# A change to a kernel

A Trainium2 kernel in Tile. Each change is traced through the code before it is run; then its result is given, and at the end why.

## The inputs

From the reference program:

~~~python
D_MODEL = 1024
BATCH = 1
SEQ = 512
DEPTH = 1
EPS = 1e-6
POOL_WINDOWS = (2, 4, 8, 16)
POOL_GROUPS = 4
POOL_WIDTH = D_MODEL // 2
POOL_GROUP_DIM = POOL_WIDTH // POOL_GROUPS
DN_HEADS = 8
DN_HEAD_DIM = 128
DN_WIDTH = DN_HEADS * DN_HEAD_DIM
CONV_WIDTH = 4
CHUNK = 64
PEER_HEADS = 8
N_KEYS = 128
N_EXPERTS = N_KEYS * N_KEYS
PEER_TOPK = 16
PEER_HALF = 128
PEER_QUERY_DIM = 2 * PEER_HALF
PEER_BLOCK = 64
SPLIT_POINTS = (
    POOL_WIDTH,
    POOL_WIDTH + 3 * DN_WIDTH,
    POOL_WIDTH + 4 * DN_WIDTH,
    POOL_WIDTH + 4 * DN_WIDTH + DN_HEADS,
    POOL_WIDTH + 4 * DN_WIDTH + 2 * DN_HEADS,
    POOL_WIDTH + 4 * DN_WIDTH + 2 * DN_HEADS + D_MODEL,
)
IN_COLS = POOL_WIDTH + 4 * DN_WIDTH + 2 * DN_HEADS + 2 * D_MODEL
HEAD_DIM = 64
NSA_HEADS = 8
NSA_KV_HEADS = 2
SWA_HEADS = 8
SWA_KV_HEADS = 2
CMP_BLOCK = 32
CMP_STRIDE = 16
CMP_HIDDEN = 256
SLC_BLOCK = 64
N_SELECT = 16
NSA_WINDOW = 512
SWA_WINDOW = 128
Q_BLOCK = 128
RMS_EPS = 1e-6
NEG = -1e30
def setup_inputs(seed=0):
    out = dict(first_inputs(seed))
    for name, value in second_inputs(seed + 1).items():
        if name != "x":
            out[name + "_2"] = value
    return out
def setup_inputs(seed=0):
    import zlib
    import numpy as np
    out = dict(_drawn_inputs(seed))
    spreads = {}
    factors = {'b_ada_2': 4.03, 'g_post_2': 2.67, 'pe_cmp_k_2': 64.0, 'pe_cmp_v_2': 8.0}
    for name, (base, spread) in spreads.items():
        noise = np.random.default_rng([zlib.crc32(name.encode()), seed]).standard_normal(out[name].shape)
        drawn = base * np.exp(spread * noise) if base else spread * noise
        out[name] = __import__('jax').numpy.asarray(drawn.astype(out[name].dtype))
    for name, factor in factors.items():
        out[name] = (out[name] * factor).astype(out[name].dtype)
    return out
~~~

## The kernel

This version passes the check below. Parts that the changes do not touch are left out, as marked.

~~~python
from contextlib import ExitStack
import numpy as np
import concourse.bass as bass
import concourse.tile as tile
from concourse import mybir
from concourse._compat import with_exitstack
F32 = mybir.dt.float32
F16 = mybir.dt.float16
BF16 = mybir.dt.bfloat16
I32 = mybir.dt.int32
U32 = mybir.dt.uint32
AF = mybir.ActivationFunctionType
ALU = mybir.AluOpType
AX = mybir.AxisListType
PSUM = bass.MemoryType.PSUM
DRAM = bass.MemoryType.DRAM
P = 128
S = 512
D = 1024
KD = 8
NH = 8
NCH = 4
EPS = 1e-6
NEG = -1e30
# ... lines 25 to 30 stand in the diff
for _name, _w in (("mix_norm_w", 8), ("ffn_norm_w", 8), ("final_norm_w", 8), ("g_pre", 8), ("g_post", 8),
                  ("b_ada", 24), ("conv_w", 96), ("pool_scale", 4), ("dn_norm_w", 1), ("a_log", 1),
                  ("dt_bias", 1), ("sinks", 8), ("pe", 64)):
    PC[_name] = (_n, _w)
    _n += _w
NPC = _n
# ... lines 37 to 43 stand in the diff
C2 = {}
_n = 0
for _name, _w in (("dist", 512), ("dist_swa", 256), ("cmp_dist", 4 * 31), ("cmp_valid", 4),
                  ("slope", 8), ("nslope", 8), ("islope", 8), ("qs", 4)):
    C2[_name] = (_n, _w)
    _n += _w
NC2 = _n
def shape_constants():
    p = np.arange(P)
    c1 = np.zeros((P, NC1), np.float32)
    def put(c, t, name, v):
        o, w = t[name]
        v = np.asarray(v, np.float32)
        c[: v.shape[0], o:o + w] = v.reshape(v.shape[0], w)
    put(c1, C1, "ident", np.eye(P))
    put(c1, C1, "ones", np.ones((P, P)))
    put(c1, C1, "mask_u", np.where(p[None, :] >= p[:, None], 0.0, NEG))
    put(c1, C1, "mask_l", np.where(p[None, :] < p[:, None], 0.0, NEG))
    lv = []
    for l in range(7):
        b = 1 << l
        i, j = p[:, None] // b, p[None, :] // b
        lv.append((i % 2 == 1) & (j == i - 1))
    put(c1, C1, "levels", np.stack(lv, 1))
    put(c1, C1, "ecol", np.broadcast_to(np.eye(8)[None], (P, 8, 8)))
# ... lines 69 to 74 stand in the diff
    put(c2, C2, "dist", np.where(dist >= 0, -dist, -1e33))
    v = np.arange(256)[None]
    dist = p[:, None] - (v - 128)
    put(c2, C2, "dist_swa", np.where((dist >= 0) & (dist < 128), -dist, -1e33))
    slopes = 2.0 ** -(np.arange(8) + 1.0)
    t = np.arange(4)[None, :, None] * 128 + p[:, None, None]
    dist = t - (np.arange(31) * 16 + 31)[None, None, :]
    put(c2, C2, "cmp_dist", np.where(dist >= 0, -dist, -1e33).reshape(P, -1))
    put(c2, C2, "cmp_valid", (np.arange(4)[None] * 128 + p[:, None] >= 31))
# ... lines 84 to 96 stand in the diff
K0 = 6.0
URGENT = {"d1": (0, 0), "d": (50, 50), "u": (50, 50)}
R2 = 3
TK = (1.6, 1.2, 1.0)
@with_exitstack
def tile_model(ctx: ExitStack, tc: tile.TileContext, A, out, dbg=None, stop=None):
    nc = tc.nc
    dbg = dbg or {}
    def dump(name, ap):
        if name in dbg:
            nc.sync.dma_start(dbg[name], ap)
    V, G, T = nc.vector, nc.gpsimd, nc.tensor
    act = nc.scalar.activation
    cp = ctx.enter_context(tc.tile_pool(name="consts", bufs=1))
    res = ctx.enter_context(tc.tile_pool(name="resid", bufs=1))
    xp = ctx.enter_context(tc.tile_pool(name="xparts", bufs=1))
    smp = ctx.enter_context(tc.tile_pool(name="small", bufs=2))
    wp = ctx.enter_context(tc.tile_pool(name="wstream", bufs=1))
    banks = {}
    def psum_pools(stack, **sizes):
        banks.clear()
        for name, bufs in sizes.items():
            banks[name] = stack.enter_context(tc.tile_pool(name="ps" + name, bufs=bufs, space=PSUM))
    ps1 = ExitStack()
    psum_pools(ps1, pm=3, pa=4, pt=1)
    drp = ctx.enter_context(tc.tile_pool(name="dram", bufs=1, space=DRAM))
    phase = ExitStack()
    pools = {}
    def slab(name, shape=(P, 512), dt=F32):
        if pools["s"] is None:
            return pools["2"].tile([P, D], F32, tag="ring", name=name, bufs=RING)[:, :512]
        return pools["s"].tile(list(shape), dt, tag="slab", name=name)
    def ptile(name, shape, dt=F32):
        return pools["p"].tile(list(shape), dt, tag="p", name=name)
    def pm(name="pm", shape=(P, 512)):
        return banks["pm"].tile(list(shape), F32, tag="pm", name=name)
    def pa(name="pa", shape=(P, 512)):
        return banks["pa"].tile(list(shape), F32, tag="pa", name=name)
    hT = res.tile([P, KD, S], F32, name="hT")
    for i in range(4):
        nc.sync.dma_start(hT[:, 2 * i:2 * i + 2, :], A["xT"][:, 2 * i:2 * i + 2, :])
    pc = cp.tile([P, NPC], F32, name="pc")
# ... lines 139 to 145 stand in the diff
    def pcol(name):
        o, w = PC[name]
        return pc[:, o:o + w]
    ident = k1("ident")
    ones = k1("ones")
    ecol = k1("ecol").rearrange("p (j m) -> p j m", j=8)
    levels = k1("levels").rearrange("p (l m) -> p l m", l=7)
    epsc = cp.tile([P, 1], F32, name="epsc")
    V.memset(epsc, EPS)
    ones_b = cp.tile([P, P], BF16, name="ones_b")
    V.memset(ones_b, 1.0)
    sel3 = cp.tile([P, 8], BF16, name="sel3")
    V.tensor_copy(sel3, k1("sel3"))
    rows3 = cp.tile([P, S], BF16, name="rows3")
    V.memset(rows3, 0.0)
    rows3g = cp.tile([P, S], BF16, name="rows3g")
    V.memset(rows3g, 0.0)
    def pow2(ss, n, nm):
        sb = smp.tile([P, 8], BF16, tag="ssb", name="ssb", bufs=4)
        V.tensor_copy(sb[:, :n], ss[:, :n])
        q = "pt" if "pt" in banks else "pm"
        ps = banks[q].tile([P, 1], F32, tag=q, name="ps_ss")
        for u in range(n):
            T.matmul(ps, ones_b, sb[:, u:u + 1], start=(u == 0), stop=(u == n - 1))
        mi = smp.tile([P, 1], I32, tag="mi", name="mi", bufs=4)
        V.tensor_scalar(mi, ps.bitcast(I32), 1, 0x7F800000, op0=ALU.logical_shift_right, op1=ALU.bitwise_and)
        sc = smp.tile([P, 2], I32, tag="sc" + nm, name="sc" + nm, bufs=(6 if nm == "w" else 1))
        V.tensor_scalar(sc[:, 0:1], mi, -1.0, float(204 << 23), op0=ALU.mult, op1=ALU.add)
        V.tensor_scalar(sc[:, 1:2], mi, 1.0, float(50 << 23), op0=ALU.mult, op1=ALU.add)
# ... lines 175 to 177 left out
    def plan(key, src, n, kind, group=None, usplit=False):
        place[key] = len(seq)
        seq.append(dict(key=key, src=src, n=n, kind=kind, group=group or key, usplit=usplit))
    plan("ab", A["w_ab"], 320, "split")
    for u in range(26):
        plan(("in", u), A["w_in"][u], 2048, "split")
        if u >= 14:
            plan(("ada", u - 14), A["w_ada"][u - 14], 2048, "raw")
    for u in range(2):
        plan(("pool_up", u), A["w_pool_up"][u], 2048, "split", group="pool_up")
    for u in range(4):
        plan(("dn_up", u), A["w_dn_up"][u], 2048, "split")
    for u in range(4):
        plan(("mix", u), A["w_mix_out"][u], 2048, "split")
    plan("keys", A["keys"], 2048, "raw")
    for u in range(8):
        plan(("q", u), A["w_query"][u], 2048, "split")
    order, fresh = [], list(range(R1, 32))
    for i in range(R1):
        order.append(i)
        while fresh and len(order) * R1 < (i + 1) * 32:
            order.append(fresh.pop(0))
# ... lines 200 to 206 stand in the diff
            events.append(("L", order[i + 2]))
        if i + 1 < 32:
            events.append(("C", order[i + 1]))
        events.append(("U", order[i]))
    for e, g in events:
        if e == "D":
            for u in range(2):
                plan(("d", g, u), A["down"][g * 2 + u], 2048, "split", group=("d", g))
        elif e == "U":
            for u in range(2):
                plan(("u", g, u), A["up"][g * 2 + u], 2048, "split", group=("u", g), usplit=g != order[31])
    for u in range(2):
        plan(("nat", u), A["w_nat"][u], 4 * 408, "split", group="nat")
    for u in range(2):
        plan(("in2", u), A["w_in2"][u], 2048, "split")
    for src in range(2):
        plan(("in2", 2 + src), A["w_in2"][2 + src], 2048, "split")
    for u in range(4, 15):
        plan(("in2", u), A["w_in2"][u], 2048, "split")
    for u in range(2):
        plan(("nsa", u), A["w_o_nsa"][u], 2048, "split")
    for u in range(15, 19):
        plan(("in2", u), A["w_in2"][u], 2048, "split")
    for u in range(2):
        plan(("swa", u), A["w_o_swa"][u], 2048, "split")
    for u in range(4):
        plan(("out", u), A["w_out"][u], 2048, "split")
    members = {}
    for e in seq:
        members.setdefault(e["group"], []).append(e)
    at = {"load": 0, "stat": 0, "split": 0}
# ... lines 238 to 240 left out
    def advance(i, loads=False, split=0):
        while at["load"] <= min(i + LOAD, len(seq) - 1):
# ... lines 243 to 248 left out
        def stat():
# ... lines 250 to 253 left out
            m = members[e["group"]]
            j = m.index(e)
            if j == 0:
                gstat[e["group"]] = smp.tile([P, 4], F32, tag="ss", name="ss", bufs=4)
            junk = wp.tile([P, 2048], BF16, tag="junk", name="junk", bufs=1)
            ss = gstat[e["group"]]
# ... lines 260 to 264 left out
        def split_unit():
            e = seq[at["split"]]
            if e["kind"] != "raw":
                n = e["n"]
                if e["usplit"]:
                    sp = pools["2"].tile([P, 2, 2048], F16, tag="usp", name="usp", bufs=2)
                else:
                    sp = wp.tile([P, 2, 2048], F16, tag="sp", name="sp", bufs=3)
                act(sp[:, 0, :n], e["raw"][:, :n], AF.Copy, scale=e["s"])
                rq["lo"] = V.scalar_tensor_tensor(sp[:, 1, :n], e["raw"][:, :n], e["s"], sp[:, 0, :n],
                                                  op0=ALU.mult, op1=ALU.subtract)
                e["sp"] = sp
            at["split"] += 1
        def ahead(k):
            key = seq[at[k]]["key"]
            name = "d1" if key[0] == "d" and (key[1] < R1 or key[1] in order[1:R2]) else key[0]
            p = URGENT.get(name, (0, 0))[k == "split"]
            return tc.high_priority(p) if p else ExitStack()
        while at["stat"] <= min(i + STAT, len(seq) - 1):
            with ahead("stat"):
                stat()
        while at["split"] <= min(i + (split or SPLIT), len(seq) - 1):
# ... lines 287 to 299 left out
    def descale(e, isx, k=1.0):
        d = smp.tile([P, 1], F32, tag="dsc", name="dsc", bufs=6)
# ... lines 302 to 304 left out
        T.matmul(ps, wh, xh, start=start, stop=False)
        T.matmul(ps, wh, xl, start=False, stop=False)
        T.matmul(ps, wl, xh, start=False, stop=stop)
# ... lines 308 to 311 left out
    def norm_add(nm, x, w=None, eng=V):
        n = x.shape[-1]
        sq = slab("sq")[:, :n]
        act(sq, x, AF.Square, scale=1.0 if w is None else w)
        if "acc" in nm:
            eng.tensor_tensor(nm["acc"], nm["acc"], sq, op=ALU.add)
        else:
            nm["acc"] = sq
    def norm_cols(nm):
        nt = nm["acc"].shape[-1] // P
        ps = pa("ps_n", (P, 4))
# ... lines 323 to 325 left out
    def rstd_cols(v):
        r = smp.tile([P, 4], F32, tag="rstd", name="rstd", bufs=6)[:, 0:v.shape[-1]]
        act(r, v, AF.Sqrt, bias=epsc, scale=1.0 / D)
        V.reciprocal(r, r)
        return r
    def cols_bcast(r):
        nt = r.shape[-1]
        ps = pa("ps_nb")
        for i in range(nt):
            T.matmul(ps[:, i * P:i * P + P], r[:, i:i + 1].to_broadcast([P, P]), ident, start=True, stop=True)
        return ps[:, 0:nt * P]
    def weight_bound(wcol, n, nm):
        jk = smp.tile([P, 16], F32, tag="wbj", name="wbj", bufs=1)
        ss = smp.tile([P, 4], F32, tag="wbs", name="wbs", bufs=1)
        V.scalar_tensor_tensor(jk[:, :n], wcol, 1.0, wcol, op0=ALU.mult, op1=ALU.mult, accum_out=ss[:, 0:1])
        return pow2(ss, 1, nm)
    def norm3_scale(wname, nm):
        w = pcol(wname)
        s, inv = weight_bound(w, 8, nm)
        sx = cp.tile([P, 3], F32, name="sx" + nm)
        V.tensor_scalar(sx[:, 0:1], s, 1.0 / 32.0, None, op0=ALU.mult)
        V.tensor_scalar(sx[:, 1:2], inv, 32.0, None, op0=ALU.mult)
        ws = cp.tile([P, 8], F32, name="ws" + nm)
        V.tensor_scalar(ws, w, sx[:, 0:1], None, op0=ALU.mult)
        return ws, sx[:, 1:2], (s, inv)
    def norm3(nm, sl, ws, each=None, pool=False):
        r = cols_bcast(rstd_cols(norm_cols(nm)))
        for k in range(KD):
            v = slab("nv")[:, :sl.stop - sl.start]
            V.scalar_tensor_tensor(v, xs[k][:, sl], ws[:, k:k + 1], r, op0=ALU.mult, op1=ALU.mult)
            if each is not None:
                each(k, v)
            nc.scalar.copy(xn[k][0][:, sl], v)
            (G if pool and k % 2 else V).tensor_tensor(xn[k][1][:, sl], v, xn[k][0][:, sl], op=ALU.subtract)
    def spread3(rows3, v):
# ... lines 361 to 363 left out
        V.tensor_tensor(t[0:8], v, rows3[0:8], op=ALU.subtract)
        V.tensor_copy(b[0:8], t[0:8])
        V.tensor_copy(rows3[32:40], b[0:8])
        V.tensor_tensor(rows3[64:72], t[0:8], b[0:8], op=ALU.subtract)
    def row_bcast(ps, j):
        T.matmul(ps, sel3[0:96, j:j + 1].to_broadcast([96, P]), rows3[0:96], start=True, stop=True)
    xs = [hT[:, k, :] for k in range(KD)]
    xnp = [xp.tile([P, 2, S], F16, name=f"xn{k}") for k in range(KD)]
    xn = [(t[:, 0], t[:, 1]) for t in xnp]
    HA, HB = slice(0, 256), slice(256, 512)
    pools["s"] = phase.enter_context(tc.tile_pool(name="slab1", bufs=22))
    pools["q"] = phase.enter_context(tc.tile_pool(name="q8", bufs=6))
    q8 = lambda nm, shape=(P, NCH, 4, P), dt=F32: pools["q"].tile(list(shape), dt, tag="q8", name=nm)
    advance(-1, loads=True)
    nrm = {}
    for k in range(KD):
        norm_add(nrm, xs[k])
# ... lines 381 to 388 stand in the diff
            e["dsc"] = descale(e, isx)
        if ct % 2 and ct >= 28:
            modulation(ct // 2 - 14)
        return ps, e["dsc"]
    e = need("ab")
    w = e["sp"][:, :, :320].rearrange("p a (k m) -> p a k m", k=KD)
    ps = pm("ps_ab")
    for k in range(KD):
        mm3(ps[0:40], w[:, 0, k], w[:, 1, k], xn[k][0], xn[k][1], k == 0, k == KD - 1)
    abp = slab("abp")
    act(abp[0:40], ps[0:40], AF.Copy, scale=descale(e, isx)[0:40])
    conv_w = pcol("conv_w").rearrange("p (c j) -> p c j", j=4)
    def conv_silu(ps, dsc, c, o):
        cw = smp.tile([P, 4], F32, tag="cw", name="cw", bufs=4)
# ... lines 403 to 405 left out
        for s in (1, 2, 3):
            V.scalar_tensor_tensor(y[:, s:], ps[:, :S - s], cw[:, 3 - s:4 - s], y[:, s:],
                                   op0=ALU.mult, op1=ALU.add)
        act(o, y.rearrange("p (n m) -> p n m", n=NCH), AF.Silu)
    def delta_gen(half, q4, k4, v4_):
        h0 = half * 4
        st = None
        yield
        for n in range(NCH):
            f4 = lambda t: t[:, n].rearrange("p r m -> p (r m)")
            qn, kn, vn_ = f4(q4), f4(k4), f4(v4_)
            v4 = lambda t: t.rearrange("p (r m) -> p r m", r=4)
            R4 = lambda r: slice(r * P, (r + 1) * P)
            cb = lambda t: t[:, n, h0:h0 + 4, None].to_broadcast([P, 4, P])
            gb = pa("ps_gb")
            for r in range(4):
                T.matmul(gb[:, R4(r)], sel3[0:96, h0 + r:h0 + r + 1].to_broadcast([96, P]),
                         rows3g[0:96, n * P:(n + 1) * P], start=True, stop=True)
            d1, d2 = slab("d1"), slab("d2")
            for r in range(4):
                g1 = gcol[:, n, h0 + r:h0 + r + 1]
                V.scalar_tensor_tensor(d1[:, R4(r)], gb[:, R4(r)], g1, k1("mask_u"), op0=ALU.subtract, op1=ALU.min)
                V.scalar_tensor_tensor(d2[:, R4(r)], gb[:, R4(r)], g1, k1("mask_l"), op0=ALU.subtract, op1=ALU.min,
                                       reverse0=True)
            V.tensor_tensor(kdcol[:, n, h0:h0 + 4], v4(gb)[:, :, P - 1], gcol[:, n, h0:h0 + 4], op=ALU.subtract)
# ... lines 431 to 436 left out
            pk, pq = pa("ps_kk"), pa("ps_kq")
# ... lines 438 to 440 left out
            L = d2
            for r in range(4):
                V.scalar_tensor_tensor(L[:, R4(r)], pk[:, R4(r)], bcol[:, n, h0 + r:h0 + r + 1], d2[:, R4(r)],
# ... lines 444 to 447 left out
            pt, pv = pa("ps_kt"), pa("ps_vt")
            for r in range(4):
                T.transpose(pt[:, R4(r)], kn[:, R4(r)], ident)
                T.transpose(pv[:, R4(r)], vn_[:, R4(r)], ident)
# ... lines 452 to 456 left out
            lb = lambda l: levels[:, l, None, :].to_broadcast([P, 4, P])
            Tm, Rm = slab("Tm"), slab("Rm")
            G.tensor_tensor(v4(Tm), v4(L), lb(0), op=ALU.mult)
            G.tensor_tensor(v4(Tm), ident[:, None, :].to_broadcast([P, 4, P]), v4(Tm), op=ALU.subtract)
            yield
            pr = pa("ps_r")
            for r in range(4):
                T.transpose(pr[:, R4(r)], Tm[:, R4(r)], ident)
            nc.scalar.copy(Rm, pr)
            yield
            for l in range(1, 7):
                lm = slab("lm")
                G.tensor_tensor(v4(lm), v4(L), lb(l), op=ALU.mult)
                px = pa("ps_x")
# ... lines 471 to 509 left out
            if n < NCH - 1:
# ... lines 511 to 513 left out
                s2 = slab("st")
# ... lines 515 to 520 left out
                st = s2
# ... lines 522 to 533 left out
        V.scalar_tensor_tensor(ab_[r8], xa_[r8], 0.0, ab_[r8], op0=ALU.max, op1=ALU.add)
# ... lines 535 to 553 left out
        V.tensor_tensor(becol, ecol_g, bcol, op=ALU.mult)
# ... lines 555 to 562 left out
    for half in range(2):
        tl = [q8(part) for part in "qkv"]
        rows = pa("ps_rows")
        for i in range(3):
            for r in range(4):
                ct = half * 12 + i * 4 + r
# ... lines 569 to 583 left out
        V.tensor_scalar(rr[0:8], rr[0:8], k1("qscale")[0:8], None, op0=ALU.mult)
# ... lines 585 to 595 left out
    for _ in range(GJ):
# ... lines 597 to 600 left out
    nc.scalar.dma_start(crow, bass.AP(tensor=A["c"].tensor, offset=A["c"].offset, ap=[[0, P], [1, D]]))
# ... lines 602 to 610 left out
        ps, dsc = in_tile(24 + g)
        steps(1, GT[0])
        t = slab("xa")
        act(t, ps, AF.Copy, scale=dsc)
# ... lines 615 to 620 left out
    def pool_sum(g):
# ... lines 622 to 624 left out
        while sh < win_:
            s2 = slab("psum")
# ... lines 627 to 633 left out
        V.tensor_tensor(t[:, :win_ - 1], s_[:, :win_ - 1], k1("rcount")[:, :win_ - 1], op=ALU.mult)
# ... lines 635 to 637 left out
        ps = pa("ps_pool")
        T.matmul(ps, pwt[:, g, :], pds[g], start=True, stop=True)
        o = pds[g]
        act(o, ps, AF.Copy, scale=pcol("pool_scale")[:, g:g + 1])
# ... lines 642 to 645 left out
        act(hi, v, AF.Copy, scale=s)
        V.scalar_tensor_tensor(lo, v, s, hi, op0=ALU.mult, op1=ALU.subtract)
    for h in range(NH):
        ps, dsc = in_tile(28 + h)
# ... lines 650 to 672 left out
        ps = pa("ps_rb")
# ... lines 674 to 678 left out
        G.tensor_tensor(z, z, o, op=ALU.mult)
        jk = slab("jk")
        act(jk, z, AF.Square, accum_out=bb_ss[:, j:j + 1])
    gates = []
    for j in range(16):
        ps, dsc = in_tile(36 + j)
# ... lines 685 to 690 left out
        act(t, ps, AF.Sigmoid, scale=dsc)
# ... lines 692 to 768 left out
    dump("merged", gates[11])
    ws2, isx2, (s_w, inv_w) = norm3_scale("ffn_norm_w", "f")
    nrm = [{}, {}]
    dscs = {}
    def mix(u, c, sl):
# ... lines 774 to 777 left out
        ps = pm("ps_mo")[:, :sl.stop - sl.start]
        proj3(ps, e, c, [(a[:, sl], b[:, sl]) for a, b in merged])
        V.scalar_tensor_tensor(o, ps, dscs[u], o, op0=ALU.mult, op1=ALU.add)
# ... lines 781 to 783 left out
    xps = [pa("ps_xr"), pa("ps_xr")]
    def to_rows(k, v):
        T.transpose(xps[k // 4][:, k % 4 * P:k % 4 * P + P], v[:, 0:P], ident)
    for u in range(2):
        for c in range(2):
            mix(u, c, slice(0, S))
# ... lines 790 to 801 left out
    px = phase.enter_context(tc.tile_pool(name="px", bufs=1))
    stage1 = ExitStack()
    s1 = stage1.enter_context(tc.tile_pool(name="stage1", bufs=1))
    pools["s"] = stage1.enter_context(tc.tile_pool(name="slab2", bufs=14))
    keys = raw("keys").rearrange("p (j m) -> p j m", j=16)
    xrow = px.tile([P, D], F32, tag="row", name="xrow")
    for i in range(2):
        act(xrow[:, i * 512:i * 512 + 512], xps[i], AF.Copy, scale=isx2)
    xnd = [(a[:, P:], b[:, P:]) for a, b in xn]
    vi = s1.tile([P, 2048], F32, name="vi")
    val = vi[:, 0:1024].rearrange("p (t f h k) -> p t f h k", t=4, f=2, h=NH)
    idx = vi.bitcast(U32)[:, 1024:2048].rearrange("p (t f h k) -> p t f h k", t=4, f=2, h=NH)
# ... lines 814 to 825 left out
    for j in range(16):
        h, f = divmod(j, 2)
# ... lines 828 to 839 left out
            e["dsc"] = descale(e, isx2)
        qT = slab("pq")
        act(qT, ps, AF.Copy, scale=e["dsc"])
        ps = pa("ps_sc")
        for tt in range(4):
            T.matmul(ps[:, tt * P:(tt + 1) * P], qT[:, tt * P:(tt + 1) * P], keys[:, j, :], start=True, stop=True)
        sc, sc2 = slab("sc"), slab("sc2")
        nc.scalar.copy(sc, ps)
        top16([(sc[:, tt * P:(tt + 1) * P], sc2[:, tt * P:(tt + 1) * P], val[:, tt, f, h], idx[:, tt, f, h])
               for tt in range(4)])
# ... lines 850 to 956 stand in the diff
        t = px.tile([P, 4, TD], F32, tag="gelu", name="gelu", bufs=3)
        gs = None
        for i in range(4):
            e = need(("d", g, i // 2))
            last[0] = place["d", g, i // 2]
            if gs is None:
                gs = descale(e, isx2)
                cs = smp.tile([P, 2], F32, tag="cs", name="cs", bufs=R1 + 4)
                V.tensor_scalar(cs[:, 0:1], e["s"], wk[:, 0:1], None, op0=ALU.mult)
                V.tensor_scalar(cs[:, 1:2], e["inv"], wk[:, 1:2], None, op0=ALU.mult)
                csg[g] = cs
            ps = pm("ps_d")
            proj3(ps[:, :TD], e, i % 2, xnd)
            act(t[:, i, :], ps[:, :TD], AF.Gelu, scale=gs)
            if g >= R1:
                tick(TK[0])
        if g < R1:
            nc.scalar.dma_start(ged[g], t.rearrange("p i t -> p (i t)"))
        else:
            gelu[g] = t
    def load_gelu(g):
        t = px.tile([P, 4, TD], F32, tag="gelu", name="gelu", bufs=3)
# ... lines 979 to 999 stand in the diff
        es = [need(("u", g, u)) for u in range(2)]
        if g not in yds:
            yds[g] = smp.tile([P, 1], F32, tag="yd", name="yd", bufs=3)
            V.tensor_tensor(yds[g], es[0]["inv"], cs[:, 1:2], op=ALU.mult)
        sl = piece or slice(0, TD)
        n = sl.stop - sl.start
        for dt_ in range(KD):
# ... lines 1007 to 1013 stand in the diff
            if nm is not None:
                x = xs[dt_][:, nm[0]]
                norm_add(nm[1], x)
                norm_add(nm[2], x, pcol("final_norm_w")[:, dt_:dt_ + 1], eng=G)
            elif piece is None and dt_ % 2:
                tick(TK[1] if g >= R1 else TK[2])
    LAG = 4
    rows_, ysum = {}, []
    def fetch(s):
        r = pools["2"].tile([P, D], F32, tag="ring", name="ring", bufs=RING)
        src = A["down_rows"] if s < P else A["up"].rearrange("u p (a m) -> (u p a) m", a=2)
        G.indirect_dma_start(out=r, out_offset=None, in_=src,
                             in_offset=bass.IndirectOffsetOnAxis(ap=rowi[:, s // P, s % P:s % P + 1], axis=0))
        rows_[s] = r
    def row_step(s):
        r = rows_.pop(s)
        if s < P:
            jk = pools["2"].tile([P, D], F32, tag="ysum", name="rjunk", bufs=1)
            V.scalar_tensor_tensor(jk, r, 1.0, xrow, op0=ALU.mult, op1=ALU.mult, accum_out=rowu[:, s:s + 1])
            if s == P - 1:
                act(rowu, rowu, AF.Gelu)
                V.tensor_tensor(rowg, rowg, rowu, op=ALU.mult)
            return
        s -= P
        g = rowg[:, s:s + 1]
        if not ysum:
            y = pools["2"].tile([P, D], F32, tag="ysum", name="ysum", bufs=1)
            V.tensor_scalar(y, r, g, None, op0=ALU.mult)
            ysum.append(y)
        else:
            V.scalar_tensor_tensor(ysum[0], r, g, ysum[0], op0=ALU.mult, op1=ALU.add)
    def tick(n):
        rq["t"] += n
        while rq["in"] < LAG:
            fetch(rq["in"])
            rq["in"] += 1
        while rq["out"] < min(int(rq["t"]), 2 * P):
            while rq["in"] <= min(rq["out"] + LAG, 2 * P - 1):
                fetch(rq["in"])
                rq["in"] += 1
            with tc.issue_after(rq["ins" if "ins" in rq else "lo"].ins):
                row_step(rq["out"])
            rq["out"] += 1
    def rows_done():
        tick(1000)
        y = ysum[0]
        for i in range(2):
            ps = pa("ps_yt")
            for j in range(4):
                T.transpose(ps[:, j * P:(j + 1) * P], y[:, (i * 4 + j) * P:(i * 4 + j + 1) * P], ident)
            o = hT[:, i * 4:i * 4 + 4, 0:P]
            V.tensor_tensor(o, o, ps.rearrange("p (j m) -> p j m", j=4), op=ALU.add)
    ev = list(events)
    def early(n=1):
        for _ in range(n):
            if ev[0] == ("D", R1 - 1) or ev[0][1] < R1 and ev[0][0] == "D":
                expert_down(ev.pop(0)[1])
    for op in PLAN.split():
        if op == "D":
# ... lines 1073 to 1080 stand in the diff
    pools["2"] = phase.enter_context(tc.tile_pool(name="stage2", bufs=1))
    pools["s"] = None
    nU = 0
    load_gates(order[0], nc.scalar)
    for e_, g in ev:
        if e_ == "D":
            expert_down(g)
        elif e_ == "L":
            load_gelu(g)
        elif e_ == "C":
            combine(g)
            if nU + 2 < 32:
                load_gates(order[nU + (1 if g == order[0] else 2)])
# ... lines 1094 to 1099 left out
    for sl, pc_ in ((slice(0, 384), slice(0, 256)), (slice(384, 512), slice(256, 384))):
        nm = (sl, {}, {})
        expert_up(order[30], pc_)
        expert_up(order[31], pc_, nm)
# ... lines 1104 to 1106 left out
        t = smp.tile([P, 4], F32, tag="r1b", name="r1b", bufs=2)[:, :n // P]
        V.tensor_tensor(t, r1, r1, op=ALU.mult)
        V.tensor_tensor(t, t, pB, op=ALU.mult)
        r2 = rstd_cols(t)
        V.tensor_tensor(r2, r2, r1, op=ALU.mult)
        t = cols_bcast(r2)
        for k in range(KD):
# ... lines 1114 to 1116 left out
            V.scalar_tensor_tensor(xn[k][1][:, sl], v, gss[:, 8 + k:9 + k], xn[k][0][:, sl],
                                   op0=ALU.add, op1=ALU.subtract)
        x2s.append((sl, r1))
# ... lines 1120 to 1122 left out
    pools["s"] = phase.enter_context(tc.tile_pool(name="slab3", bufs=SL3))
# ... lines 1124 to 1129 left out
    def p2(ct):
        e = need(("in2", ct // 2))
        if ct < 2:
            ps = p01[ct]
        else:
            ps = pm("ps_in2")
            proj3(ps, e, ct % 2, xn)
# ... lines 1137 to 1139 left out
    def tproj(ct, nm, f=AF.Copy, k=None):
        ps, dsc = p2(ct)
        if k is not None:
            d = smp.tile([P, 1], F32, tag="dq", name="dq", bufs=2)
# ... lines 1144 to 1146 left out
        act(t, ps, f, scale=dsc)
# ... lines 1148 to 1155 left out
    for tt in range(4):
        ps = pm("ps_nat")
# ... lines 1158 to 1186 left out
        ps, dsc = p2(src)
# ... lines 1188 to 1233 left out
    def cmp_probs(qt):
# ... lines 1235 to 1242 left out
        for g in range(2):
            g4 = lambda t: t.rearrange("p (r c) -> p r c", r=4)
            V.tensor_tensor(g4(s_[:, g * 124:g * 124 + 124]), g4(pg[g][:, 0:124]),
                            cmp_dist[:, qt, None, :].to_broadcast([P, 4, 31]), op=ALU.add)
        s3 = s_[:, 0:248].rearrange("p (h c) -> p h c", h=NH)
# ... lines 1248 to 1250 left out
        V.tensor_tensor(s3, s3, bc(mx), op=ALU.subtract)
        V.tensor_tensor(s3, s3, bc(k2("slope")), op=ALU.mult)
        act(s_[:, 0:248], s_[:, 0:248], AF.Exp)
        l_ = smp.tile([P, NH], F32, tag="cl", name="cl", bufs=2)
# ... lines 1255 to 1258 left out
        V.tensor_tensor(s3, s3, bc(l_), op=ALU.mult)
# ... lines 1260 to 1264 left out
    for sl, r1 in x2s:
# ... lines 1266 to 1292 left out
        for i, sl in enumerate(blocks):
# ... lines 1294 to 1301 left out
    def values_a(j, qt, po):
# ... lines 1303 to 1307 left out
        for br in range(2):
            for e in range(2):
                act(ss[br, e][:, :nk], ss[br, e][:, :nk], AF.Exp, bias=nm[:, br, e:e + 1],
                    scale=2.0 ** -(j + 4 * e + 1), accum_out=l_[:, br, e:e + 1])
        V.reciprocal(l_, l_)
        gates_ = vnat[qt][:, 392:408].rearrange("p (b h) -> p b h", b=2)[:, :, HP(j)]
        V.tensor_tensor(l_, l_, gates_, op=ALU.mult)
# ... lines 1315 to 1336 left out
    def scores_b(j):
        mx = smp.tile([P, 4, 2], F32, tag="mxb", name="mxb", bufs=2)
        ss = {}
        for q2 in range(2):
# ... lines 1341 to 1348 left out
            for e in range(2):
                ss[q2, e] = s_ = slab("s")
                for qt in (q2 * 2, q2 * 2 + 1):
                    nk = P if qt == 0 else 256
                    c = qt % 2 * 256
                    V.tensor_tensor_reduce(out=s_[:, c:c + nk], in0=pss[e][:, c:c + nk], in1=k2("dist_swa")[:, -nk:],
                                           scale=1.0, scalar=-3.0e38, op0=ALU.add, op1=ALU.max,
# ... lines 1356 to 1363 left out
        V.tensor_tensor(mx, mx, b4(sinks), op=ALU.max)
        V.tensor_tensor(nm, mx, b4(nsl), op=ALU.mult)
# ... lines 1366 to 1373 left out
        V.tensor_tensor(l_, l_, es, op=ALU.add)
# ... lines 1375 to 1395 left out
        V.tensor_scalar(d, dsc, 0.5, None, op0=ALU.mult)
# ... lines 1397 to 1399 left out
        ps, dsc = p2(zc + 2 * j + ab)
        d = half(dsc)
        t = slab("zt")
        act(t, ps, AF.Tanh, scale=d)
        V.scalar_tensor_tensor(t, t, 1.0, ps, op0=ALU.add, op1=ALU.mult)
# ... lines 1405 to 1408 left out
        V.scalar_tensor_tensor(t, t, d, po, op0=ALU.mult, op1=ALU.mult)
# ... lines 1410 to 1413 left out
        ps, dsc = p2(21 + i)
        t = slab("mgate")
        act(t, ps, AF.Tanh, scale=half(dsc))
# ... lines 1417 to 1423 left out
    pos = {}
    for i, (j, x) in enumerate(units):
        if i + 1 < len(units):
            scores(units[i + 1])
        if x in (0, "b"):
            pos[j] = po = banks["po"].tile([P, 512], F32, tag="po", name="ps_o")
# ... lines 1430 to 1496 left out
        ps = pm("ps_out")[:, :sl.stop - sl.start]
# ... lines 1498 to 1512 left out
    for i, sl in enumerate((HA, HB)):
# ... lines 1514 to 1524 left out
def layout(i):
    f = lambda a: np.asarray(a)
    L = {}
# ... lines 1528 to 1530 left out
    def put(name, v):
        o, w = PC[name]
        pc[: v.shape[0], o:o + w] = v.reshape(v.shape[0], w)
# ... lines 1534 to 1543 left out
    for nm in ("a_log", "dt_bias"):
        o, _ = PC[nm]
# ... lines 1546 to 1554 left out
    order = [part * 8 + half * 4 + r for half in range(2) for part in range(3) for r in range(4)]
# ... lines 1556 to 1569 left out
    up = f(i["peer_up"])[0].reshape(64, 2, P, D)
# ... lines 1571 to 1606 left out
~~~

## The check

Each version is built for the chip and then run in the instruction-level simulator with its race detector on. The run must end, and the outputs must be finite and agree with the reference within bounds. A version can fail by a data race, a semaphore race, a deadlock, NaN or inf, wrong values, a read of memory that it has not written, or a refusal by the build. The simulator fills memory that was never written with NaN and refuses most reads of bytes that still belong to an earlier tile. Tile gives a tile its slot at its first write; tiles of one tag take their slots in the order in which the code first writes them, while other ready work may be reordered; a deadlock over slots is found when the kernel is built.

## Change 1, to the kernel above

~~~diff
--- before.py
+++ after.py
@@ -25,6 +25,7 @@
 GSC = 16384.0
 PAIRS = [(a, b) for a in range(16) for b in range(16) if (a + 1) * (b + 1) <= 16]
 NPAIR = len(PAIRS)
+FIRST = [16, 24, 29, 33, 36, 38, 40, 42, 43, 44, 45, 46, 47, 48, 49, 1000]
 PAIR_ROWS = [(0, 1, 16), (1, 1, 8), (2, 1, 5), (3, 1, 4), (4, 1, 3), (5, 3, 2), (8, 8, 1)]
 PC = {}
 _n = 0
@@ -37,7 +38,7 @@
 C1 = {}
 _n = 0
 for _name, _w in (("ident", 128), ("ones", 128), ("mask_u", 128), ("mask_l", 128), ("levels", 7 * 128),
-                  ("ecol", 64), ("sel3", 8), ("qscale", 1), ("rcount", 16)):
+                  ("ecol", 64), ("sel3", 8), ("qscale", 1), ("rcount", 16), ("pidx", 3)):
     C1[_name] = (_n, _w)
     _n += _w
 NC1 = _n
@@ -69,6 +70,7 @@
     put(c1, C1, "sel3", np.concatenate([np.eye(32, 8)] * 3))
     put(c1, C1, "qscale", np.where(np.arange(8) < 4, 128.0 ** -0.5, 1.0)[:, None])
     put(c1, C1, "rcount", np.broadcast_to(1.0 / (np.arange(16)[None] + 1.0), (P, 16)))
+    put(c1, C1, "pidx", np.arange(3)[None] * P + p[:, None])
     c2 = np.zeros((P, NC2), np.float32)
     v = np.arange(512)[None]
     dist = p[:, None] - (v - 384)
@@ -84,13 +86,13 @@
     for name, v in (("slope", slopes), ("nslope", -slopes), ("islope", 1 / slopes)):
         put(c2, C2, name, np.broadcast_to(v[None], (P, 8)))
     put(c2, C2, "qs", 0.125 / slopes[np.arange(4)[None] + 4 * (p[:, None] // 64)])
-    c3 = np.concatenate([np.repeat(np.arange(P), 2), np.repeat(np.arange(NPAIR), 16)])
+    step = np.append(np.diff([0] + FIRST)[:15], 0)
+    c3 = np.concatenate([np.repeat(v, 8) for v in (np.array(FIRST), step, np.arange(16))])
     return c1, c2, np.broadcast_to(c3[None], (P, c3.size)).astype(np.float16)
-R1 = 12
+R1 = 24
 TD = 384
 RING = 6
-AH = ()
-PLAN = "D D s0 D D s1 g0 D g1 g2 D g3 D s2 g4 D g5 g6 D g7 D s3 g8 D g9 g10 D g11"
+PLAN = "D s1 D s2 D s3 D D D s0"
 SL3 = 40
 DEC = 17
 GS, GJ, GT = (0,) * 8 + (1, 1, 1, 1), 200, (0, 0)
@@ -139,7 +141,7 @@
     nc.scalar.dma_start(pc, A["pc"])
     c1 = cp.tile([P, NC1], F32, name="c1")
     nc.sync.dma_start(c1, A["c1"])
-    c3 = cp.tile([P, 2 * P + 16 * NPAIR], F16, name="c3")
+    c3 = cp.tile([P, 3 * P], F16, name="c3")
     def k1(name):
         o, w = C1[name]
         return c1[:, o:o + w]
@@ -200,7 +202,8 @@
     events = [("D", g) for g in range(R1)]
     for i in range(32):
         if i == 0:
-            events += [("D", order[1]), ("D", order[2]), ("L", order[0]), ("C", order[0])]
+            events += [("D", g) for g in order[1:3] if g >= R1] + [("L", g) for g in order[:2] if g < R1]
+            events.append(("C", order[0]))
         elif 1 < i + 1 < 32 and order[i + 1] >= R1 and i + 1 > 2:
             events.append(("D", order[i + 1]))
         if i + 2 < 32 and order[i + 2] < R1:
@@ -381,8 +384,16 @@
     ws, isx, _ = norm3_scale("mix_norm_w", "m")
     norm3(nrm, slice(0, S), ws, pool=True)
     nc.sync.dma_start(c3, A["c3"])
+    gd = drp.tile([128 * P * TD, 1], F32, name="gdram")
+    zero = cp.tile([P, TD], F32, name="zero")
+    V.memset(zero, 0.0)
+    def clear_gates(g):
+        nc.sync.dma_start(gd.rearrange("(g i p t) o -> g p i (t o)", g=32, i=4, p=P)[g],
+                          zero[:, None, :].to_broadcast([P, 4, TD]))
     def in_tile(ct):
         e = need(("in", ct // 2))
+        if 8 <= ct < 40:
+            clear_gates(ct - 8)
         ps = pm("ps_in")
         proj3(ps, e, ct % 2, xn)
         if "dsc" not in e:
@@ -850,107 +861,81 @@
     wk = cp.tile([P, 2], F32, name="wk")
     V.tensor_scalar(wk[:, 0:1], s_w, 2.0 ** -37, None, op0=ALU.mult)
     V.tensor_scalar(wk[:, 1:2], inv_w, 2.0 ** 23, None, op0=ALU.mult)
-    iota_m = c3[:, 0:2 * P].rearrange("p (m e) -> p m e", e=2)
-    iota_c = c3[:, 2 * P:].rearrange("p (c k) -> p c k", k=16)
-    selT = s1.tile([P, 4, TD], F16, name="selT")
-    i1T, i2T, ghT, glT = (selT[:, i] for i in range(4))
-    gd = drp.tile([TD // 32, 2, P, 64, 32], F32, name="gdram")
+    first_, step_, iota_ = (c3[:, i * P:(i + 1) * P].rearrange("p (a h) -> p a h", h=NH) for i in range(3))
     ged = drp.tile([R1, P, 4 * TD], F32, name="gedram")
     rowg = px.tile([P, P], F32, name="rowg")
     rowi = px.tile([P, 2, P], I32, name="rowi")
     rowu = px.tile([P, P], F32, name="rowu")
+    gate_w = [rowg] + [px.tile([P, P], F32, name=f"gw{i}") for i in range(3)]
+    gate_i = [rowi[:, 0]] + [px.tile([P, P], I32, name=f"gi{i}") for i in range(3)]
+    def over_a(o, a, b, op):
+        V.tensor_tensor(o, a, b[:, :, None, :].to_broadcast([P, 16, 16, NH]), op=op)
+    def sum_a(o, t):
+        n = 8
+        while n:
+            d = t[:, 0:n] if n > 1 else o
+            V.tensor_tensor(d if n > 1 else o[:, None], t[:, 0:n], t[:, n:2 * n], op=ALU.add)
+            n //= 2
     def select(tt):
-        sl = slice((tt - 1) * P, tt * P)
-        if tt in AH:
-            advance(last[0], split=2)
-        idf = slab("idf")[:, 0:256].rearrange("p (f h k) -> p f h k", f=2, h=NH)
-        V.tensor_copy(idf, idx[:, tt])
-        V.tensor_scalar(idf[:, 0], idf[:, 0], float(P), None, op0=ALU.mult)
+        ih = smp.tile([P, 2, 16, NH], F16, tag="ih", name="ih", bufs=1)
+        V.tensor_copy(ih, idx[:, tt].rearrange("p f h k -> p f k h"))
+        di = smp.tile([P, 16, NH], F16, tag="di", name="di", bufs=1)
+        V.memset(di[:, 15], 0.0)
+        V.tensor_tensor(di[:, 0:15], ih[:, 0, 1:16], ih[:, 0, 0:15], op=ALU.subtract)
         cand = slab("cand")[:, :NH * NPAIR].rearrange("p (h c) -> p h c", h=NH)
-        cide = slab("cide")[:, :NH * NPAIR].rearrange("p (h c) -> p h c", h=NH)
         o = 0
         for a0, na, nb in PAIR_ROWS:
             n = na * nb
             shp = [P, NH, na, nb]
-            dst = lambda t: t[:, :, o:o + n].rearrange("p h (a b) -> p h a b", a=na)
-            A1 = lambda t: t[:, 0, :, a0:a0 + na, None].to_broadcast(shp)
-            B1 = lambda t: t[:, 1, :, None, 0:nb].to_broadcast(shp)
-            V.tensor_tensor(dst(cand), A1(val[:, tt]), B1(val[:, tt]), op=ALU.add)
-            G.tensor_tensor(dst(cide), A1(idf), B1(idf), op=ALU.add)
+            V.tensor_tensor(cand[:, :, o:o + n].rearrange("p h (a b) -> p h a b", a=na),
+                            val[:, tt, 0, :, a0:a0 + na, None].to_broadcast(shp),
+                            val[:, tt, 1, :, None, 0:nb].to_broadcast(shp), op=ALU.add)
             o += n
         tp = slab("tp")
         top = tp[:, 0:P].rearrange("p (h k) -> p h k", h=NH)
         ex = tp[:, P:2 * P].rearrange("p (h k) -> p h k", h=NH)
-        sel = tp[:, 2 * P:3 * P].rearrange("p (h k) -> p h k", h=NH)
+        ef = tp[:, 2 * P:3 * P]
         pos = tp.bitcast(U32)[:, 3 * P:4 * P].rearrange("p (h k) -> p h k", h=NH)
         c2_ = slab("cand2").rearrange("p (h c) -> p h c", h=NH)
         top16([(cand[:, h, :], c2_[:, h, :NPAIR], top[:, h], pos[:, h]) for h in range(NH)])
-        p16 = smp.tile([P, NH, 16], F16, tag="p16", name="p16", bufs=1)
-        V.tensor_copy(p16, pos)
-        prs = {}
-        for h in range(NH + 2):
-            if h < NH:
-                eq = slab("eq", (P, NPAIR, 16), F16)
-                V.tensor_tensor(eq, iota_c, p16[:, h, None, :].to_broadcast([P, NPAIR, 16]), op=ALU.is_equal)
-                prs[h] = s1.tile([P, NPAIR, 16], F32, tag="eqp", name="eqp", bufs=3)
-                G.tensor_tensor(prs[h], eq, cide[:, h, :, None].to_broadcast([P, NPAIR, 16]), op=ALU.mult)
-            if h >= 2:
-                V.tensor_reduce(sel[:, h - 2, :], prs[h - 2].rearrange("p c k -> p k c"), AX.X, ALU.add)
+        p16, st, i1, i2 = (smp.tile([P, 16, NH], F16, tag=t, name=t, bufs=1) for t in ("p16", "st", "i1", "i2"))
+        ge, t1, t2 = (s1.tile([P, 16, 16, NH], F16, tag=t, name=t, bufs=1) for t in ("ge", "gt1", "gt2"))
+        each = lambda t: t[:, None].to_broadcast([P, 16, 16, NH])
+        V.tensor_copy(p16, pos.rearrange("p h k -> p k h"))
+        over_a(ge, each(p16), first_, ALU.is_ge)
+        over_a(t2, ge, step_, ALU.mult)
+        over_a(t1, ge, di, ALU.mult)
+        sum_a(st, t2)
+        sum_a(i1, t1)
+        V.tensor_tensor(st, p16, st, op=ALU.subtract)
+        V.tensor_tensor(i1, i1, ih[:, 0, 0:1].to_broadcast([P, 16, NH]), op=ALU.add)
+        over_a(ge, each(st), iota_, ALU.is_equal)
+        over_a(t2, ge, ih[:, 1], ALU.mult)
+        sum_a(i2, t2)
+        V.scalar_tensor_tensor(ef.rearrange("p (h k) -> p k h", h=NH), i1, float(P), i2, op0=ALU.mult, op1=ALU.add)
         V.tensor_tensor(ex, top, top[:, :, 0:1].to_broadcast([P, NH, 16]), op=ALU.subtract)
         act(ex, ex, AF.Exp)
         sm = smp.tile([P, NH, 1], F32, tag="sm", name="sm", bufs=1)
         V.tensor_reduce(sm, ex, AX.X, ALU.add)
         V.reciprocal(sm, sm)
-        if tt == 0:
-            V.tensor_tensor(rowg.rearrange("p (h k) -> p h k", h=NH), ex, sm.to_broadcast([P, NH, 16]), op=ALU.mult)
-            e0, e1 = rowi[:, 0], rowi[:, 1]
-            V.tensor_copy(e0, tp[:, 2 * P:3 * P])
-            r = smp.tile([P, 2, P], I32, tag="ei", name="ei", bufs=1)
-            V.tensor_scalar(r[:, 0], e0, 127, 1, op0=ALU.bitwise_and, op1=ALU.logical_shift_left)
-            V.tensor_scalar(r[:, 1], e0, 7, 1, op0=ALU.logical_shift_right, op1=ALU.bitwise_and)
-            V.tensor_scalar(e1, e0, -256, None, op0=ALU.bitwise_and)
-            V.tensor_tensor(r[:, 0], r[:, 0], r[:, 1], op=ALU.bitwise_or)
-            V.tensor_tensor(e1, e1, r[:, 0], op=ALU.bitwise_or)
+        V.tensor_tensor(gate_w[tt].rearrange("p (h k) -> p h k", h=NH), ex, sm.to_broadcast([P, NH, 16]), op=ALU.mult)
+        if tt:
+            V.tensor_scalar(gate_i[tt], ef, float(TD), k1("pidx")[:, tt - 1:tt], op0=ALU.mult, op1=ALU.add)
             return
-        V.tensor_tensor(ex, ex, sm.to_broadcast([P, NH, 16]), op=ALU.mult)
-        ei = smp.tile([P, 2, P], I32, tag="ei", name="ei", bufs=1)
-        V.tensor_copy(ei[:, 0], tp[:, 2 * P:3 * P])
-        V.tensor_scalar(ei[:, 1], ei[:, 0], P - 1, None, op0=ALU.bitwise_and)
-        V.tensor_scalar(ei[:, 0], ei[:, 0], 7, None, op0=ALU.logical_shift_right)
-        ef = smp.tile([P, 2, P], F32, tag="ef", name="ef", bufs=1)
-        V.tensor_copy(ef, ei)
-        ps = pa("ps_tr")
-        T.transpose(ps[:, 0:P], ef[:, 0], ident)
-        T.transpose(ps[:, P:2 * P], ef[:, 1], ident)
-        T.transpose(ps[:, 2 * P:3 * P], tp[:, P:2 * P], ident)
-        nc.scalar.copy(i1T[:, sl], ps[:, 0:P])
-        nc.scalar.copy(i2T[:, sl], ps[:, P:2 * P])
-        act(ghT[:, sl], ps[:, 2 * P:3 * P], AF.Copy, scale=GSC)
-        V.scalar_tensor_tensor(glT[:, sl], ps[:, 2 * P:3 * P], GSC, ghT[:, sl], op0=ALU.mult, op1=ALU.subtract)
-    def gate_chunk(ch):
-        stg = [s1.tile([P, 64, 32], F32, tag="stg", name="stg", bufs=3) for _ in range(2)]
-        for o8 in range(4):
-            t0 = ch * 32 + o8 * 8
-            B, Ah, Al = (slab(n_, (P, 4, P, 2), F16) for n_ in ("ohB", "ohA", "ohL"))
-            im = iota_m[:, None].to_broadcast([P, 4, P, 2])
-            col = lambda t: t[:, t0:t0 + 8].rearrange("p (q e) -> p q e", e=2)[:, :, None, :].to_broadcast([P, 4, P, 2])
-            V.tensor_tensor(Ah, im, col(i1T), op=ALU.is_equal)
-            V.tensor_tensor(B, im, col(i2T), op=ALU.is_equal)
-            G.tensor_tensor(Al, Ah, col(glT), op=ALU.mult)
-            A2 = slab("ohH", (P, 4, P, 2), F16)
-            V.tensor_tensor(A2, Ah, col(ghT), op=ALU.mult)
-            for q4 in range(2):
-                ps = pa("ps_g")
-                for r in range(4):
-                    q, e2 = divmod(q4 * 4 + r, 2)
-                    T.matmul(ps[:, r * P:(r + 1) * P], B[:, q, :, e2], A2[:, q, :, e2], start=True, stop=False)
-                    T.matmul(ps[:, r * P:(r + 1) * P], B[:, q, :, e2], Al[:, q, :, e2], start=False, stop=True)
-                tl_ = o8 * 8 + q4 * 4
-                for hf in range(2):
-                    nc.scalar.copy(stg[hf][:, :, tl_:tl_ + 4].rearrange("p i t -> p t i"),
-                                   ps.rearrange("p (t i) -> p t i", t=4)[:, :, hf * 64:hf * 64 + 64])
-        for hf in range(2):
-            nc.scalar.dma_start(gd[ch, hf].rearrange("p i t -> p (i t)"), stg[hf].rearrange("p i t -> p (i t)"))
+        e0, e1 = rowi[:, 0], rowi[:, 1]
+        V.tensor_copy(e0, ef)
+        r = smp.tile([P, 2, P], I32, tag="ei", name="ei", bufs=1)
+        V.tensor_scalar(r[:, 0], e0, 127, 1, op0=ALU.bitwise_and, op1=ALU.logical_shift_left)
+        V.tensor_scalar(r[:, 1], e0, 7, 1, op0=ALU.logical_shift_right, op1=ALU.bitwise_and)
+        V.tensor_scalar(e1, e0, -256, None, op0=ALU.bitwise_and)
+        V.tensor_tensor(r[:, 0], r[:, 0], r[:, 1], op=ALU.bitwise_or)
+        V.tensor_tensor(e1, e1, r[:, 0], op=ALU.bitwise_or)
+    def scatter(tt, h):
+        for s in range(h * 16, h * 16 + 16):
+            i = G.indirect_dma_start(out=gd, out_offset=bass.IndirectOffsetOnAxis(ap=gate_i[tt][:, s:s + 1], axis=0),
+                                     in_=gate_w[tt][:, s:s + 1], in_offset=None, compute_op=ALU.add).ins
+            tc.declare_no_dep(i, group=f"head{tt}.{h}", reason="distinct experts of a head")
+            tc.add_to_no_dep_group(f"head{tt}.{h}", i)
     gelu, gts, cexp, csg, yds = {}, {}, {}, {}, {}
     last = [0]
     def expert_down(g):
@@ -979,21 +964,16 @@
         nc.sync.dma_start(t.rearrange("p i t -> p (i t)"), ged[g])
         gelu[g] = t
     def load_gates(g, q=nc.sync):
-        gt = pools["2"].tile([P, TD // 32, 4, 32], F32, tag="gt", name="gt", bufs=2)
-        hf, o = divmod(g * 4, 64)
-        q.dma_start(gt.rearrange("p c i t -> p c (i t)"),
-                          gd[:, hf, :, o:o + 4, :].rearrange("c p i t -> p c (i t)"))
+        gt = pools["2"].tile([P, 4, TD], F32, tag="gt", name="gt", bufs=2)
+        q.dma_start(gt, gd.rearrange("(g i p t) o -> g p i (t o)", g=32, i=4, p=P)[g])
         gts[g] = gt
     def combine(g):
         t, cs = gelu.pop(g), csg[g]
         gt = gts.pop(g)
-        ct = pools["2"].tile([P, 4, 2, TD], F16, tag="cexp", name="cexp", bufs=2)
-        for i in range(4):
-            c = pools["2"].tile([P, TD], F32, tag="cf", name="cf", bufs=3)
-            V.scalar_tensor_tensor(c.rearrange("p (a b) -> p a b", b=32), gt[:, :, i, :], cs[:, 0:1],
-                                   t[:, i, :].rearrange("p (a b) -> p a b", b=32), op0=ALU.mult, op1=ALU.mult)
-            nc.scalar.copy(ct[:, i, 0, :], c)
-            G.tensor_tensor(ct[:, i, 1, :].bitcast(BF16), c, ct[:, i, 0, :], op=ALU.subtract)
+        ct = pools["2"].tile([P, 2, 4, TD], F16, tag="cexp", name="cexp", bufs=2)
+        V.scalar_tensor_tensor(t, gt, cs[:, 0:1], t, op0=ALU.mult, op1=ALU.mult)
+        nc.scalar.copy(ct[:, 0], t)
+        V.tensor_tensor(ct[:, 1].bitcast(BF16), t, ct[:, 0], op=ALU.subtract)
         cexp[g] = ct
     def expert_up(g, piece=None, nm=None):
         ct, cs = cexp[g], csg[g]
@@ -1007,7 +987,7 @@
             ps = pm("ps_u") if piece and dt_ % 2 else pa("ps_u")
             for i in range(4):
                 w = es[i // 2]["sp"].rearrange("p a (c m) -> p a c m", c=2)[:, :, i % 2, dt_ * P:(dt_ + 1) * P]
-                ch, cl = ct[:, i, 0, sl], ct[:, i, 1, sl].bitcast(BF16)
+                ch, cl = ct[:, 0, i, sl], ct[:, 1, i, sl].bitcast(BF16)
                 mm3(ps[:, :n], w[:, 0], w[:, 1], ch, cl, i == 0, i == 3)
             o = xs[dt_][:, P + sl.start:P + sl.stop]
             rq["ins"] = V.scalar_tensor_tensor(o, ps[:, :n], yds[g], o, op0=ALU.mult, op1=ALU.add)
@@ -1073,8 +1053,9 @@
             early()
         elif op[0] == "s":
             select(int(op[1:]))
-        else:
-            gate_chunk(int(op[1:]))
+            if op != "s0":
+                for h in range(NH):
+                    scatter(int(op[1:]), h)
     while ev[0][0] == "D" and ev[0][1] < R1:
         early()
     stage1.close()
~~~

### Trace

1. The hunks, in order.
   - `FIRST` is added, and `pidx` joins C1 (3 columns) and is filled with token numbers.
   - `c3` shrinks from `2 * P + 16 * NPAIR` = 1056 to `3 * P` = 384 F16 columns: `FIRST`, `step`, and 0..15, each repeated 8 times.
   - `R1` goes from 12 to 24, `AH` goes, and `PLAN` becomes "D s1 D s2 D s3 D D D s0". The first events change.
   - `gd` becomes a flat DRAM tile `[128 * P * TD, 1]`. A `zero` tile and `clear_gates` are added, called from `in_tile` for ct 8..39.
   - `selT`, `gate_chunk`, `eqp` and `stg` go. `gate_w`, `gate_i`, `over_a`, `sum_a` and `scatter` come, and `select` is rewritten.
   - `gt` becomes `[P, 4, TD]`, `ct` becomes `[P, 2, 4, TD]`, and `cf` goes.
   - `expert_up` uses the new index order. The PLAN loop calls `scatter` for s1..s3.

2. The `FIRST` table. With (a+1)(b+1) <= 16 the row lengths are 16, 8, 5, 4, 3, 2, 2, 2, then eight of 1, in all 50. Row ends are 16, 24, 29, 33, 36, 38, 40, 42, 43..49, 50. `FIRST` matches for a = 0..14, and 1000 is never reached. `step` = 16, 8, 5, ..., 1 and a final 0. For pos = 30, `ge` holds for 16, 24, 29, so `st` = 16+8+5 = 29, row 3, b = 1, which is right. For pos 0, st = 0. For pos 49, all 15 hold and st = 49, row 15, b = 0.

3. Does the F16 index arithmetic lose bits? `di` holds 15 differences of magnitude at most 127, so any partial sum in `sum_a` is at most 1905, below 2048 and exact. The sums telescope to ih[row] - ih[0], and `V.tensor_tensor(i1, i1, ih[:, 0, 0:1]...)` restores ih[0]. `di[:, 15]` is set by memset, and 1000 masks it as well. Exact.

4. Shapes. `each(t)` gives [P, a, k, h] with a broadcast; `b[:, :, None, :]` broadcasts over k. `sum_a` runs n = 8, 4, 2 in place, then n = 1 writes `o[:, None]` from t[:, 0:1] and t[:, 1:2]. `ef.rearrange("p (h k) -> p k h", h=NH)` puts the result back into h-major order, as `gate_w` has it. All are VectorE operands in SBUF. `iota_`, `first_` and `step_` come from c3, loaded by `nc.sync.dma_start(c3, A["c3"])` before use.

5. Address of a gate. `gate_i` = ef * 384 + pidx[tt-1]; the largest is 16383 * 384 + 383 = 6291455, below 2^24, so fp32 is exact, and inside `gd`, whose length is 128*128*384 = 6291456. The reading view `(g i p t) o` takes i1 = 4g + i and p = i2. The old matmul put i2 on partitions and i1 in the free dimension, so the meaning is kept. `pidx` for tt = 1 is column 0, token p, matching TD = 384 tokens after the first 128.

6. Are all of `gd`'s bytes written before they are read? `in_tile` takes ct 0..23 from the two halves, 24..27, 28..35, then 36..51. `8 <= ct < 40` gives groups 0..31 once each. `zero` is set by memset first. Each clear covers 4*128*384 elements. Yes.

7. Can accumulating DMAs lose additions? The Trainium skill says an accumulate beside another access of the same bytes loses writes, and that a repeated index in one DMA loses addends. One DMA covers 128 partitions, each with another token number, so its indices differ. The 16 DMAs of a head are declared free of each other; they hold distinct pairs (i1, i2) of one token, so they do not meet. Two heads may pick the same expert; their DMAs are in different groups, so the dependency through `gd` remains. How the builder treats `declare_no_dep` is not printed, so this stays a small risk. The accumulate is issued from GpSimd, which the skill requires.

8. Events with R1 = 24. `order` starts 0, 24, 1, 2, 3, 25, 4. At i = 0: D 24, L 0, C 0, then L 1 (order[2] < 24), C 24, U 0. i = 1: L 2, C 1, U 24. i = 2: L 3, C 2, U 1. i = 4: D 25, L 4, C 25. Each C has its gelu from an earlier D or L. At most three gelu tiles are live (24, 0, 1) against bufs=3; combine frees 0 before 2 is needed. `cexp` holds two, with U 0 before C 1. `cs` has 28 slots; the 29th allocation follows U 0. PLAN's six D's are followed by the loop up to D 23, stopping at D 24. No cycle shows.

9. Space. Stage 1 loses `selT` 3072, `eqp` 9600 and `stg` 24576 bytes and gains 12288 for `ge`, `gt1`, `gt2`. Stage 2 loses `cf` 4608 and gains 3072 in px. The constants gain 1536 for `zero` and lose 1344 from `c3`. The total cannot be formed from what is printed; growth elsewhere is about 1 KiB.

10. `combine`. `V.scalar_tensor_tensor(t, gt, cs[:, 0:1], t, ...)` overwrites t elementwise, then `ct[:, 0]` and `ct[:, 1]` are made from it. `expert_up` reads `ct[:, 0, i, sl]` and `ct[:, 1, i, sl].bitcast(BF16)`. The layout agrees.

11. Scale of the gates. What replaces `GSC`? The old code had `act(ghT[:, sl], ps[:, 2 * P:3 * P], AF.Copy, scale=GSC)` and the same factor in `glT`, so `gd` held gate * 2^14. The new `gate_w[tt]` is `ex` times `sm`, with no factor, and `scatter` adds it unchanged. `combine` has no `GSC` either.

12. Was the 2^14 removed downstream? The unchanged lines are `V.tensor_scalar(wk[:, 0:1], s_w, 2.0 ** -37, ...)` and `V.tensor_scalar(wk[:, 1:2], inv_w, 2.0 ** 23, ...)`. `pow2` gives exponent fields 204 - m and 50 + m; (204-127)+(50-127) = 0, so s * inv = 1. Then cs0 * cs1 = 2^(-37+23) = 2^-14. The up weights carry s and `yds` carries their inv times cs1. The old product was 2^14 * 2^-14 = 1. The new one is 2^-14.

13. Consequence. `rq["ins"] = V.scalar_tensor_tensor(o, ps[:, :n], yds[g], o, ...)` now adds the expert output of tokens 128..511 divided by 16384. The left-out lines are the same in both versions, so they cannot restore a factor that the passing version did not need. Tokens 0..127 go through `rowg` and stay right. In addition, `ct` in F16 sits 2^14 lower, which costs precision but gives no NaN.

14. Weighing. The index algebra, the clears, the events and the layouts close. The lost `GSC` is certain on every schedule: the expert layer almost vanishes for 384 of 512 tokens, and the values stay finite. An ordering or builder objection about the no-dependency groups is possible but not shown. The forecast is wrong values.

Verdict before the run: it gives wrong values (chance of passing: 5 in 100).

### Result

The version failed with a data race.

~~~text
RaceCondition: Single-core race (core 0)
READ(gdram_207) without proper synchronization with prior op WRITE(gdram_207) that updates DMASW6_49 to 320, but this READ only waited on DMASW6_49 >= 304. Both are SDMA packets (numbered per (queue, engine) ring, over the whole run, in the order their producers registered them): prior is packet #158 on SWDGE queue 0 (qPoolDynamic) engine 13; current is packet #160 on SWDGE queue 0 (qPoolDynamic) engine 13: same ring (engine 13), but no packet from #158 up to (not including) #160 carries DMB, and a bit on the later packet itself orders nothing before it. Remedy: DMB on the earlier packet (or o [cut]
Prior Instruction I-7603 :  PL DMACopy wait:S[DMASW6_49]>=304 out=[dt.float32@gdram_207_set:[[1, 6291456], [1, 1]]] in=[dt.float32@gw1_6670_set+30:[[128, 128], [1, 1]], dt.int32@gi1_6673_set+30:[[128, 128], [1, 1]], R[Pool_last_index_7601]] queue=qPoolDynamic mode=Copy oob_is_err=True cce_op=AluOpType.add single_packet=False ant_dge_precooked=False  update:S[DMASW6_49]+=16
Current Instruction I-7612 :  PL DMACopy wait:S[DMASW0_49]>=320 out=[dt.float32@gdram_207_set:[[1, 6291456], [1, 1]]] in=[dt.float32@gw1_6670_set+33:[[128, 128], [1, 1]], dt.int32@gi1_6673_set+33:[[128, 128], [1, 1]], R[Pool_last_index_7610]] queue=qPoolDynamic mode=Copy oob_is_err=True cce_op=AluOpType.add single_packet=False ant_dge_precooked=False  update:S[DMASW0_49]+=16
~~~

## Trying a fix

The message sets I-7603 (`gw1` column 30, head 1) against I-7612 (column 33, head 2). Both accumulate into `gdram`. I-7603 raises DMASW6_49 to 320; only 304 was awaited, and I-7612's own wait is DMASW0_49 >= 320. The remedy text is cut. Packets #158 and #160 share a ring, which does not order the later read after the earlier write. Heads may choose the same expert for a token, so an addition can be lost. The lines with `declare_no_dep` and `add_to_no_dep_group` set this off; likely column 32 displaces head 1 as last writer and column 33 skips column 32. Step 7's surviving dependency is refuted. A repair needs an order through `gd`; dropping both calls supplies it. Separately, steps 11 to 13 hold: the product must regain the factor `GSC`.

~~~diff
--- before.py
+++ after.py
@@ -860,5 +860,5 @@
                for tt in range(4)])
     wk = cp.tile([P, 2], F32, name="wk")
-    V.tensor_scalar(wk[:, 0:1], s_w, 2.0 ** -37, None, op0=ALU.mult)
+    V.tensor_scalar(wk[:, 0:1], s_w, GSC * 2.0 ** -37, None, op0=ALU.mult)
     V.tensor_scalar(wk[:, 1:2], inv_w, 2.0 ** 23, None, op0=ALU.mult)
     first_, step_, iota_ = (c3[:, i * P:(i + 1) * P].rearrange("p (a h) -> p a h", h=NH) for i in range(3))
@@ -933,8 +933,6 @@
     def scatter(tt, h):
         for s in range(h * 16, h * 16 + 16):
-            i = G.indirect_dma_start(out=gd, out_offset=bass.IndirectOffsetOnAxis(ap=gate_i[tt][:, s:s + 1], axis=0),
-                                     in_=gate_w[tt][:, s:s + 1], in_offset=None, compute_op=ALU.add).ins
-            tc.declare_no_dep(i, group=f"head{tt}.{h}", reason="distinct experts of a head")
-            tc.add_to_no_dep_group(f"head{tt}.{h}", i)
+            G.indirect_dma_start(out=gd, out_offset=bass.IndirectOffsetOnAxis(ap=gate_i[tt][:, s:s + 1], axis=0),
+                                 in_=gate_w[tt][:, s:s + 1], in_offset=None, compute_op=ALU.add)
     gelu, gts, cexp, csg, yds = {}, {}, {}, {}, {}
     last = [0]
~~~

Each of the 3 * 128 scatters should now wait for the one before it, so no accumulate reads `gd` before an earlier addition lands, and `load_gates` follows the last. `GSC * 2.0 ** -37` is 2^-23, which makes the product with 2^23 equal 1 and gives `ct` its former F16 range. No tile grows. The remaining risks are a changed schedule and a later fault in the new selection that the race hid; both look modest. Chance of passing: 80 in 100.

The patched version passed the check.

The run confirms that without the group calls no race is reported, and that the outputs agree once `GSC` is in `wk`. It does not test either edit alone, nor the likely account of the dropped edge, and the patched version was not run on a chip. The patch cures the race with more order than needed: it gives up the freedom among the 16 scatters of a head, whose cells are distinct if `top16`, whose lines are left out, returns distinct positions. It also orders scatters of different `tt`, whose tokens differ, but the groups of the change did not exempt those from each other either.

## Why change 1 failed

The rule is from the message and the Trainium skill's DMA page: an accumulate reads its bytes and writes them later, and nothing holds them in between. Two heads of one token may choose the same expert, so a chip could lose an addend when they do (not run). Before the change no DMA accumulated into `gd`: `gate_chunk` summed the heads in PSUM by matmul and wrote each part of `gd` by one plain DMA.

The second fault has a rule of arithmetic: a factor taken out on one side has to leave the other side too. The factor 2^-14 of `cs` stood against `GSC` in the old gates, and `GSC * 2.0 ** -37` restores the product of 1.

The trace in hindsight. Step 7 went wrong: "their DMAs are in different groups, so the dependency through `gd` remains." It saw that two heads can hit one cell, and then took an edge to each of 16 mutually unordered DMAs for granted, calling the builder's handling "a small risk". In the printed code no line ties a later head to all 16: `scatter` gives two group calls and no explicit dependency. That need was visible; how the tracker drops the edge was not. Step 14 then ranked this below the scale.

Steps 11 to 13 hold by arithmetic, but the first run stopped at the race before any outputs were compared.

Step 9 files the 3072 bytes of px under stage 2, though `px` is open in stage 1 too, and omits the 12 bytes of `pidx`; neither changes a finding.

To carry over. Where accumulating scatters into one DRAM tensor are exempted from dependencies in groups, check that each later access from outside a group, be it another scatter or a plain DMA, has an order after every member of that group that may hit the same cell, not just after one.
